# Three fast product groups in the first down-projection round, with half of the first block's operand sums formed earlier and the group positions rearranged

A Trainium2 kernel in Tile, reviewed for correctness before it was run.

## The reference

~~~python
import math
import jax, jax.numpy as jnp
from jax import lax
import numpy as np
D_MODEL = 2048
BATCH = 1
SEQ = 256
DEPTH = 2
HEAD_DIM = 128
MIX_WIDTH = D_MODEL
ATTN_HEADS = (MIX_WIDTH // 2) // HEAD_DIM
ATTN_WIDTH = ATTN_HEADS * HEAD_DIM
GMLP_WIDTH = MIX_WIDTH - ATTN_WIDTH
GMLP_GROUPS = 8
GMLP_GROUP_DIM = GMLP_WIDTH // GMLP_GROUPS
CHUNK = 128
DILATED_BRANCHES = ((128, 1), (512, 4), (2048, 16))
ROPE_THETA = 10000.0
D_FF = 4 * D_MODEL
NORM_EPS = 1e-6
LN_EPS = 1e-5
IN_WIDTH = 3 * ATTN_WIDTH + 2 * GMLP_WIDTH
kernel_name = "hybrid_dilated_attn_gmlp_trunk"
def rms_norm(x, g):
    xf = x.astype(jnp.float32)
    y = xf * lax.rsqrt(jnp.mean(xf * xf, axis=-1, keepdims=True) + NORM_EPS)
    return (y * g.astype(jnp.float32)).astype(x.dtype)
def layer_norm(x, g, b):
    xf = x.astype(jnp.float32)
    mu = jnp.mean(xf, axis=-1, keepdims=True)
    xc = xf - mu
    var = jnp.mean(xc * xc, axis=-1, keepdims=True)
    y = xc * lax.rsqrt(var + LN_EPS) * g.astype(jnp.float32) + b.astype(jnp.float32)
    return y.astype(x.dtype)
def rotary(x, pos):
    half = HEAD_DIM // 2
    inv_freq = ROPE_THETA ** (-jnp.arange(half, dtype=jnp.float32) / half)
    ang = pos.astype(jnp.float32)[:, None] * inv_freq[None, :]
    cos = jnp.cos(ang)[None, :, None, :]
    sin = jnp.sin(ang)[None, :, None, :]
    xf = x.astype(jnp.float32)
    x1, x2 = xf[..., :half], xf[..., half:]
    return jnp.concatenate([x1 * cos - x2 * sin, x2 * cos + x1 * sin], axis=-1).astype(x.dtype)
def dilated_branch(q, k, v, window, dilation):
    B, S, H, Dh = q.shape
    blk = window // dilation
    span = dilation * blk
    s_pad = -(-S // span) * span
    nb = s_pad // span
    pad = ((0, 0), (0, s_pad - S), (0, 0), (0, 0))
    def blocks(t):
        return jnp.pad(t, pad).reshape(B, nb, blk, dilation, H, Dh)
    def with_prev(t):
        prev = jnp.concatenate([jnp.zeros_like(t[:, :1]), t[:, :-1]], axis=1)
        return jnp.concatenate([prev, t], axis=2)
    qb = blocks(q)
    kc = with_prev(blocks(k))
    vc = with_prev(blocks(v))
    scores = jnp.einsum('bnqrhd,bnkrhd->bnrhqk', qb, kc,
                        preferred_element_type=jnp.float32) * (Dh ** -0.5)
    qi = jnp.arange(blk)[:, None]
    kj = jnp.arange(2 * blk)[None, :]
    dist = qi - kj + blk
    key_idx = jnp.arange(nb)[:, None, None] * blk - blk + kj[None]
    valid = (dist >= 0)[None] & (dist <= blk)[None] & (key_idx >= 0)
    scores = jnp.where(valid[None, :, None, None], scores, -jnp.inf)
    m = jnp.max(scores, axis=-1, keepdims=True)
    p = jnp.exp(scores - m)
    l = jnp.sum(p, axis=-1, keepdims=True)
    o = jnp.einsum('bnrhqk,bnkrhd->bnqrhd', p / l, vc.astype(jnp.float32))
    lse = jnp.transpose((m + jnp.log(l))[..., 0], (0, 1, 4, 2, 3))
    o = o.reshape(B, s_pad, H, Dh)[:, :S]
    lse = lse.reshape(B, s_pad, H)[:, :S]
    return o, lse
def dilated_attention(q, k, v):
    outs, lses = [], []
    for window, dilation in DILATED_BRANCHES:
        o, lse = dilated_branch(q, k, v, window, dilation)
        outs.append(o)
        lses.append(lse)
    w = jax.nn.softmax(jnp.stack(lses, axis=0), axis=0)
    return jnp.einsum('nbsh,nbshd->bshd', w, jnp.stack(outs, axis=0))
def chunked_gmlp(u, v, ln_g, ln_b, w_s, b_s):
    B, S, _ = u.shape
    nc = S // CHUNK
    v = layer_norm(v.reshape(B, S, GMLP_GROUPS, GMLP_GROUP_DIM), ln_g, ln_b)
    v = v.reshape(B, nc, CHUNK, GMLP_GROUPS, GMLP_GROUP_DIM)
    causal = jnp.tril(jnp.ones((CHUNK, CHUNK), dtype=w_s.dtype))
    sp = jnp.einsum('gts,bcsgd->bctgd', w_s * causal[None], v) \
        + jnp.transpose(b_s)[None, None, :, :, None]
    out = u.reshape(B, nc, CHUNK, GMLP_GROUPS, GMLP_GROUP_DIM) * sp
    return out.reshape(B, S, GMLP_WIDTH)
def setup_inputs(seed: int = 0) -> dict:
    key = jax.random.key(seed)
    ks = jax.random.split(key, 13)
    f32 = jnp.float32
    nrm = lambda k, shape, s: jax.random.normal(k, shape, f32) * s
    return {
        "x": nrm(ks[0], (BATCH, SEQ, D_MODEL), 1.0),
        "norm1_g": 1.0 + nrm(ks[1], (DEPTH, D_MODEL), 0.02),
        "w_in": nrm(ks[2], (DEPTH, D_MODEL, IN_WIDTH), D_MODEL ** -0.5),
        "gmlp_ln_g": 1.0 + nrm(ks[3], (DEPTH, GMLP_GROUPS, GMLP_GROUP_DIM), 0.02),
        "gmlp_ln_b": nrm(ks[4], (DEPTH, GMLP_GROUPS, GMLP_GROUP_DIM), 0.02),
        "w_spatial": nrm(ks[5], (DEPTH, GMLP_GROUPS, CHUNK, CHUNK), CHUNK ** -0.5),
        "b_spatial": 1.0 + nrm(ks[6], (DEPTH, GMLP_GROUPS, CHUNK), 0.1),
        "w_out": nrm(ks[7], (DEPTH, MIX_WIDTH, D_MODEL), MIX_WIDTH ** -0.5),
        "norm2_g": 1.0 + nrm(ks[8], (DEPTH, D_MODEL), 0.02),
        "w_up": nrm(ks[9], (DEPTH, D_MODEL, D_FF), D_MODEL ** -0.5),
        "w_down": nrm(ks[10], (DEPTH, D_FF, D_MODEL), D_FF ** -0.5),
        "final_g": 1.0 + nrm(ks[11], (D_MODEL,), 0.02),
    }
def reference(x, norm1_g, w_in, gmlp_ln_g, gmlp_ln_b, w_spatial, b_spatial,
              w_out, norm2_g, w_up, w_down, final_g):
    B, S, _ = x.shape
    pos = jnp.arange(S, dtype=jnp.int32)
    splits = [ATTN_WIDTH, 2 * ATTN_WIDTH, 3 * ATTN_WIDTH, 3 * ATTN_WIDTH + GMLP_WIDTH]
    for l in range(DEPTH):
        h = rms_norm(x, norm1_g[l])
        z = h @ w_in[l]
        q, k, v, gu, gv = jnp.split(z, splits, axis=-1)
        heads = (B, S, ATTN_HEADS, HEAD_DIM)
        q = rotary(q.reshape(heads), pos)
        k = rotary(k.reshape(heads), pos)
        attn = dilated_attention(q, k, v.reshape(heads)).reshape(B, S, ATTN_WIDTH)
        gm = chunked_gmlp(jax.nn.gelu(gu), jax.nn.gelu(gv), gmlp_ln_g[l], gmlp_ln_b[l],
                          w_spatial[l], b_spatial[l])
        mix = jnp.concatenate([attn.astype(x.dtype), gm.astype(x.dtype)], axis=-1)
        x = x + mix @ w_out[l]
        h2 = rms_norm(x, norm2_g[l])
        x = x + jnp.square(jax.nn.relu(h2 @ w_up[l])) @ w_down[l]
    return rms_norm(x, final_g)
_drawn_inputs = setup_inputs
def setup_inputs(seed=0):
    import zlib
    import numpy as np
    out = dict(_drawn_inputs(seed))
    spreads = {}
    factors = {'norm1_g': 3.218, 'gmlp_ln_g': 7.991, 'gmlp_ln_b': 8.0, 'final_g': 8.41, 'norm2_g': 8.0}
    for name, (base, spread) in spreads.items():
        noise = np.random.default_rng([zlib.crc32(name.encode()), seed]).standard_normal(out[name].shape)
        drawn = base * np.exp(spread * noise) if base else spread * noise
        out[name] = __import__('jax').numpy.asarray(drawn.astype(out[name].dtype))
    for name, factor in factors.items():
        out[name] = (out[name] * factor).astype(out[name].dtype)
    return out
~~~

## The kernel before

This version passed the check below.

Parts that the change does not touch are left out, as marked.

~~~python
import math
from contextlib import ExitStack
import concourse.bass as bass
import concourse.tile as tile
from concourse import mybir
from concourse._compat import with_exitstack
F32 = mybir.dt.float32
F32R = mybir.dt.float32r
I32 = mybir.dt.int32
AF = mybir.ActivationFunctionType
OP = mybir.AluOpType
AX = mybir.AxisListType
P = 128
D = 2048
S = 256
DEPTH = 2
KC = D // P
NH = 8
AW = NH * P
INW = 5 * AW
DFF = 4 * D
NORM_EPS = 1e-6
LN_EPS = 1e-5
SCALE = P ** -0.5
GC0 = math.sqrt(2.0 / math.pi)
GC1 = GC0 * 0.044715
MAGIC = float(0x5F3759DF)
BRANCHES = ((128, 1), (512, 4), (2048, 16))
NEG = -1.0e30
RAW_BUFS = 7
HI_BUFS = 6
LO_BUFS = 6
FRONT = ("cosR", "nr", "rv2", "rt2", "nhalf", "mx", "den")
BUDGET = 1.2
ORDER = {1: ((7, 10), (13, 14)), 6: ((12, 15), (2, 3), (7, 8)), 7: ((7, 10), (2, 3)), 8: ()}
FINAL = (7, 7, 6)
LAST = (4, 6, 8, 10, 0, 2, 12, 14)
USUAL = ((7, 9), (2, 3), (13, 14))
WARM = 11
HALVES = 5
BEHIND, BETWEEN = 2, 1
D_SCORES, D_NORM, D_TURN, D_VALUES = 2, 1, 3, 2
def constants():
    import numpy as np
    half = P // 2
    inv = (10000.0 ** (-np.arange(half, dtype=np.float64) / half)).astype(np.float32)
    ang = (np.arange(S, dtype=np.float32)[:, None] * inv[None, :]).astype(np.float64)
    cos, sin = np.cos(ang).T, np.sin(ang).T
    cos = np.concatenate([cos, cos], 0)
    sin = np.concatenate([-sin, sin], 0)
    d = P + np.arange(P)[:, None] - np.arange(2 * P)[None, :]
    n = np.zeros(d.shape)
    for window, dilation in BRANCHES:
        n += (d >= 0) & (d <= window) & (d % dilation == 0)
    mask = np.where(n > 0, np.log(np.maximum(n, 1)), NEG)
    tri = np.triu(np.ones((P, P)))
    return np.concatenate([cos, sin, mask, tri, np.eye(P)], 1).astype(np.float32)
@with_exitstack
def trunk(ctx: ExitStack, tc: tile.TileContext, layout, xT, consts, gains, w, b_sp, w_sp, out):
    nc = tc.nc
    ctx.enter_context(tc.manual_schedule())
    cp = ctx.enter_context(tc.tile_pool(name="cp", bufs=1))
    wp = ctx.enter_context(tc.tile_pool(name="wp", bufs=1))
    fp = ctx.enter_context(tc.tile_pool(name="fp", bufs=1))
    hp = ctx.enter_context(tc.tile_pool(name="hp", bufs=1))
    tp = ctx.enter_context(tc.tile_pool(name="tp", bufs=1))
    dp = ctx.enter_context(tc.tile_pool(name="dp", bufs=1, space=bass.MemoryType.DRAM))
    pacc = ctx.enter_context(tc.tile_pool(name="pacc", bufs=1, space=bass.MemoryType.PSUM))
    paux = ctx.enter_context(tc.tile_pool(name="paux", bufs=4, space=bass.MemoryType.PSUM))
    vec, act, pe = nc.vector, nc.scalar, nc.tensor
    ARENA = {}
    for tag, size, copies in (("spb", 1024, 1), ("wsp", 1024, 1), ("vt", 2048, 1), ("k", 512, 2), ("tmpA", 1024, 1),
                              ("q", 512, 1), ("p1", 512, 1), ("p0", 256, 1), ("pt", 384, 2), ("tmpB", 1024, 1)):
        ARENA[tag] = [sum(a[1] * a[2] for a in ARENA.values()), size, copies, 0]
    FIRST = 4096
    shared = [None]
    ar = tp.tile([P, sum(a[1] * a[2] for a in ARENA.values()) - FIRST], F32, name="ar")
    inner_flat = ar[:, 0:2048]
    inner = inner_flat.rearrange("p (k t) -> p k t", k=NH)
    stage, stage_one = ar[:, 2048:3840], ar[:, 3840:4096]
    rest_sums = ar[:, 4096:5120].rearrange("p (k t) -> p k t", k=4)
    def new_shared(dtype):
        shared[0] = tp.tile([P, FIRST], dtype, name="shared", tag="shared", bufs=1)
    def t32(name, shape, bufs=1, tag=None):
        if (tag or name) in ARENA:
            a = ARENA[tag or name]
            o = a[0] + a[3] % a[2] * a[1]
            a[3] += 1
            t = shared[0][:, o:o + math.prod(shape)] if o < FIRST else ar[:, o - FIRST:o - FIRST + math.prod(shape)]
            return t if len(shape) == 1 else t.rearrange("p (a b) -> p a b", a=shape[0])
        pool = fp if (tag or name) in FRONT else tp
        return pool.tile([P, *shape], F32, name=name, tag=tag or name, bufs=bufs)
    bank_at = [0]
    def acc_bank(i=None, of=4):
        if i is None:
            i = bank_at[0] = (bank_at[0] + 1) % of
        return pacc.tile([P, 512], F32, name=f"acc{i}", tag=f"acc{i}")
    def aux_bank():
        return paux.tile([P, 512], F32, name="aux", tag="aux")
    class Sub:
        loads, frees = True, 1
        def __init__(self, *spec):
            self.i = len(layout)
            self.kc, self.n = spec[-2:]
            layout.append(spec)
        def load(self, parts):
            self.raw = wp.tile([P, 1024], F32, name="raw", tag="raw", bufs=RAW_BUFS)
            m = 1024 // parts
            for j in range(parts):
                nc.sync.dma_start(self.raw[:, j * m:(j + 1) * m], w[self.i][:, j * m:(j + 1) * m])
        def high(self, parts, between=None):
            self.h = wp.tile([P, 1024], F32R, name="hi", tag="hi", bufs=HI_BUFS)
            self.hi = self.h.rearrange("p (k n) -> p k n", n=self.n)
            m = 1024 // parts
            for j in range(parts):
                if between and j:
                    between()
                act.activation(self.h[:, j * m:(j + 1) * m], self.raw[:, j * m:(j + 1) * m], AF.Copy)
        def low(self, parts, between=None):
            lo = wp.tile([P, 1024], F32R, name="lo", tag="lo", bufs=LO_BUFS)
            self.lo = lo.rearrange("p (k n) -> p k n", n=self.n)
            m = 1024 // parts
            for j in range(parts):
                r = slice(j * m, (j + 1) * m)
                if between and j:
                    between()
                vec.tensor_tensor(lo[:, r], self.raw[:, r], self.h[:, r].bitcast(F32), op=OP.subtract)
    class Top(Sub):
        def high(self, parts):
            h = wp.tile([P, 1024], F32R, name="hi", tag="hi", bufs=HI_BUFS)
            self.hi = h[:, 0:512].rearrange("p (k n) -> p k n", k=2)
            act.activation(self.hi, self.left(), AF.Copy)
        def low(self, parts):
            lo = wp.tile([P, 1024], F32R, name="lo", tag="lo", bufs=LO_BUFS)
# ... lines 135 to 143 left out
    class Sums(Sub):
        loads = False
        def __init__(self, top, bottom, second):
            self.top, self.bottom, self.second = top, bottom, second
            self.n = 512
        def high(self, parts):
            t, b = self.top, self.bottom
            self.raw = (b if self.second else t).raw
# ... lines 152 to 158 left out
    con = cp.tile([P, 1024], F32, name="con")
    cols = cp.tile([P, (2 * DEPTH + 1) * KC + 2 * DEPTH * NH], F32, name="cols")
    g_all = cols[:, 0:(2 * DEPTH + 1) * KC].rearrange("p (a b) -> p a b", b=KC)
    lnb = cols[:, (2 * DEPTH + 1) * KC:].rearrange("p (a b c) -> p a b c", a=DEPTH, b=2)
    cos, sin = con[:, 0:256], con[:, 256:512]
    mask, tri, ident = con[:, 512:768], con[:, 768:896], con[:, 896:1024]
    ones = cp.tile([P, P], F32, name="ones")
    x = cp.tile([P, KC, S], F32, name="x")
    hs = hp.tile([P, KC, 2, S], F32R, name="hs")
    warm = cp.tile([P, 2], F32, name="warm")
    queue, due, behind = [], [], []
    now = [0]
    def later(delay, cost, fn):
        queue.append((now[0] + delay, cost, fn))
    def soon(delay, fn):
# ... lines 174 to 178 left out
    def run_queue(budget):
        while queue and queue[0][0] <= now[0] and budget > 0:
            _, cost, fn = queue.pop(0)
            budget -= cost
# ... lines 183 to 191 left out
    class Norm:
# ... lines 193 to 206 left out
        def square(self, c, alone=False):
# ... lines 208 to 215 left out
            else:
                vec.tensor_tensor(self.acc[0], self.acc[0], sq, op=OP.add)
        def gain(self, c):
            for j in range(c, c + 2):
                act.activation(x[:, j, :], x[:, j, :], AF.Copy, scale=g_all[:, self.g, j:j + 1])
        def fold(self):
            a, = self.acc
            vec.tensor_tensor(a[:, 0, :], a[:, 0, :], a[:, 1, :], op=OP.add)
            self.folded = True
        def factor(self, root=None):
            ps = aux_bank()
            parts = [a[:, j, :] for a in self.acc for j in range(1 if self.folded else 2)]
            for n, a in enumerate(parts):
                for tt in range(2):
                    pe.matmul(ps[:, tt:tt + 1], lhsT=a[:, tt * P:(tt + 1) * P], rhs=ones[:, 0:1],
                              start=(n == 0 and tt == 0), stop=(n == len(parts) - 1), skip_group_check=True)
            self.r = t32("nr", [2])
            rsqrt(vec, self.r, ps[:, 0:2], 1.0 / D, NORM_EPS, [2], root)
        def spread(self, copy=True):
# ... lines 235 to 241 left out
            act.activation(self.R, self.ps[:, 0:S], AF.Copy)
    def rsqrt(e, y, src, scale, eps, shape, root=None):
        tag = "x".join(map(str, shape))
        v = t32("rv", shape, tag=f"rv{tag}")
        t = t32("rt", shape, tag=f"rt{tag}")
        if root is not None:
            act.activation(y, src, AF.Sqrt, bias=root, scale=scale)
        vec.tensor_scalar(v, src, scale, eps, op0=OP.mult, op1=OP.add)
        if root is not None:
            vec.reciprocal(y, y)
        else:
            vec.tensor_scalar(t.bitcast(I32), v.bitcast(I32), 1, None, op0=OP.logical_shift_right)
            e.tensor_scalar(y.bitcast(I32), t.bitcast(I32), -1.0, MAGIC, op0=OP.mult, op1=OP.add)
        for _ in range(3 if root is None else 1):
            if e is vec:
                vec.scalar_tensor_tensor(t, y, -0.5, y, op0=OP.mult, op1=OP.mult)
                vec.tensor_tensor(t, t, v, op=OP.mult)
                vec.scalar_tensor_tensor(y, t, 1.5, y, op0=OP.add, op1=OP.mult)
                continue
            e.tensor_tensor(t, y, y, op=OP.mult)
            e.tensor_tensor(t, t, v, op=OP.mult)
            e.tensor_scalar(t, t, -0.5, 1.5, op0=OP.mult, op1=OP.add)
            e.tensor_tensor(y, y, t, op=OP.mult)
    steps = []
    left_over = []
    summed, sum_parts = [True], [None]
    def sums_ready():
        run_until(lambda: summed[0])
    def collect(fn, *args, **kw):
        n = len(steps)
        fn(*args, **kw)
        part = steps[n:]
        del steps[n:]
        return part
    def transposed(name, l, row0, nk, col0, ncols, moving, after, between=None, apart=False, of=4, cols=None):
        cols = cols or range(0, ncols, 256)
        order = [(c, k) for c in cols for k in range(0, nk, 4)]
        if between:
            h = nk // 8
            order[h:2 * h], order[2 * h:3 * h] = order[2 * h:3 * h], order[h:2 * h]
        accs = {}
        for n, (c, k0) in enumerate(order):
            if between and n == nk // 4:
                mark(between)
            wt = Sub(name, l, row0 + k0 * P, col0 + c, 4, 256)
            def mm(wt=wt, k0=k0, c=c):
                two = apart and c == cols[-1]
                if k0 == 0:
                    accs[c] = [acc_bank(of=of), acc_bank(of=of)] if two else acc_bank(of=of)
                ps = accs[c]
                for cb in range(2):
                    o = ps[cb][:, 0:S] if two else ps[:, cb * S:(cb + 1) * S]
                    for k in range(4):
                        xs = moving(k0 + k)
                        hi, lo = (t[:, k, cb * P:(cb + 1) * P] for t in (wt.hi, wt.lo))
                        first, last = k0 + k == 0 and (two or cb == 0), k0 + k == nk - 1
                        for j, (lhs, rhs) in enumerate(((hi, 0), (lo, 0), (hi, 1))):
                            if left_over and 3 * k + j == BETWEEN:
                                for call in left_over:
                                    call()
                                left_over.clear()
                            pe.matmul(o, lhsT=lhs, rhs=xs[:, rhs, :], start=(first and j == 0), stop=(last and j == 2),
                                      skip_group_check=True)
            steps.append((wt, mm, (lambda c=c: after(c, accs[c])) if k0 + 4 == nk else None))
    def fast(name, l, row0, col0, tiles, slots, fresh, last, done):
        o = []
        for p in range(2):
            top, bottom = (cls(name, l, row0 + (4 * h + 2 * p) * P, col0, 2, 512) for h, cls in enumerate((Top, Bottom)))
            upper, lower = Sums(top, bottom, False), Sums(top, bottom, True)
            def mm(p=p, top=top, bottom=bottom, upper=upper, lower=lower):
# ... lines 312 to 317 left out
                calls = []
                def product(n, a, lower_rows, tt, b, cols):
                    for k in range(2):
                        xh, xl = (a[:, 4 * lower_rows + 2 * p + k, i, tt * P:(tt + 1) * P] for i in range(2))
# ... lines 322 to 335 left out
    def natural(name, l, col0, ncols, after):
        for c in range(0, ncols, 512):
            acc = [None]
            for k0 in range(0, KC, 2):
                wt = Sub(name, l, k0 * P, col0 + c, 2, 512)
                def mm(wt=wt, k0=k0, acc=acc):
                    if k0 == 0:
                        acc[0] = [acc_bank(), acc_bank()]
                    for k in range(2):
                        for tt in range(2):
# ... lines 346 to 350 left out
                            pe.matmul(ps, lhsT=xh, rhs=lo, start=False, stop=False)
                            pe.matmul(ps, lhsT=xl, rhs=hi, start=False, stop=(k0 + k == KC - 1))
                steps.append((wt, mm, (lambda c=c, acc=acc: after(c, acc[0])) if k0 + 2 == KC else None))
    def mark(fn):
        steps.append((None, fn, None))
    def from_hs(k):
        return hs[:, k, :, :]
    def from_tiles(tiles, n):
        return lambda k: tiles[k // n][0][:, k % n, :, :]
    def new_half(cell):
        cell[0] = tp.tile([P, NH, 2, S], F32R, name="half", tag="half", bufs=2)
    def gelu(z, u, then):
        act.activation(u, z, AF.Square)
        def inner():
            vec.scalar_tensor_tensor(u, u, GC0 / (4 * GC1), z, op0=OP.add, op1=OP.mult)
            act.activation(u, u, AF.Tanh, scale=8 * GC1)
            soon(1, outer)
        def outer():
            then(u, z)
        soon(1, inner)
    def pair(ps):
        return ps.rearrange("p (a b) -> p a b", a=2)
    def update(norm, c, ps, final, last):
        alone = last and final and c == KC - 2
        for j in range(2) if alone else [slice(0, 2)]:
            xj = x[:, c + j, :] if alone else x[:, c:c + 2, :]
            vec.tensor_tensor(xj, xj, ps[j][:, 0:S] if alone else pair(ps)[:, j, :], op=OP.add)
        if final:
            if not last:
# ... lines 380 to 383 left out
    def layer(l, n1, n2, n3, last):
        par = {}
        def start():
            if l == 0:
                nc.scalar.dma_start(con, consts)
            new_shared(F32)
            sb = t32("spb", [NH, P])
            nc.scalar.dma_start(sb, bass.AP(tensor=b_sp.tensor, offset=b_sp.offset + l * AW,
                                            ap=[[0, P], [P, NH], [1, P]]))
            ws = t32("wsp", [NH, P])
            nc.scalar.dma_start(ws, w_sp[l])
            par["spb"], par["wsp"] = sb, ws
            nc.gpsimd.tensor_tensor(ws, ws, tri[:, None, :].to_broadcast([P, NH, P]), op=OP.mult)
            par["vt"] = t32("vt", [2, AW])
            par["heads"] = par["normed"] = 0
        def shift():
            for i in range(2):
# ... lines 401 to 403 left out
                for g in range(4 * i, 4 * i + 4):
                    sb = par["spb"][:, g, :]
                    vec.scalar_tensor_tensor(sb, ps[:, (g - 4 * i) * P:(g - 4 * i + 1) * P], lnb[:, l, 1, g:g + 1], sb,
                                             op0=OP.mult, op1=OP.add)
        if l:
            mark(start)
# ... lines 410 to 412 left out
        def after_v(c, ps):
            if l == 0 and c == 0:
                soon(7, lambda: values_in(c, ps))
            else:
# ... lines 417 to 427 left out
        def after_qk(name, j, ps):
# ... lines 429 to 435 left out
            vec.tensor_tensor(sw, sw, n1.sin[:, None, :].to_broadcast([P, 2, S]), op=OP.mult)
            vec.tensor_tensor(o, o, sw, op=OP.add)
            qk[name] = o
            if name == "q":
                q, k = qk["q"], qk["k"]
                later(D_SCORES, 3.0, lambda: scores(j, q, k))
        def scores(j, q, k):
            if turned:
# ... lines 444 to 454 left out
            for n, (s, p, w) in enumerate(((s1, p1, S), (s0, p0, P))):
                vec.scalar_tensor_tensor(p, s[:, 0:2 * w].rearrange("p (a b) -> p a b", a=2), SCALE,
                                         mask[:, None, 2 * P - w:].to_broadcast([P, 2, w]), op0=OP.mult, op1=OP.add)
                vec.tensor_reduce(m[:, n, :], p, axis=AX.X, op=OP.max, negate=True)
                for h in range(2):
                    act.activation(p[:, h, :], p[:, h, :], AF.Exp, bias=m[:, n, h:h + 1],
                                   accum_out=den[:, n, h:h + 1])
            later(D_NORM, 1.5, lambda: normalise(j, p1, p0, den))
        def normalise(j, p1, p0, den):
            vec.reciprocal(den, den)
            for n, p in enumerate((p1, p0)):
                for h in range(2):
                    act.activation(p[:, h, :], p[:, h, :], AF.Copy, scale=den[:, n, h:h + 1])
            later(D_TURN, 0.5, lambda: turn(j, p1, p0))
        def turn(j, p1, p0):
            pts = []
            for h in range(2):
                ps = aux_bank()
                for n, src in enumerate((p0[:, h, :], p1[:, h, 0:P], p1[:, h, P:S])):
                    pe.transpose(ps[:, n * P:(n + 1) * P], src, ident)
                pt = t32("pt", [3 * P], bufs=2)
                act.activation(pt, ps[:, 0:3 * P], AF.Copy)
                pts.append(pt)
            turned.append((j, pts))
            if j == 3:
                later(D_VALUES, 1.0, lambda: values(*turned.pop()))
        def values(j, pts):
            ps = aux_bank()
# ... lines 483 to 492 left out
            par["heads"] += 1
        def to_half(t, c, src, wait=False):
            act.activation(t[:, c:c + 2, 0, :], src, AF.Copy)
            def low():
                vec.tensor_tensor(t[:, c:c + 2, 1, :], src, t[:, c:c + 2, 0, :].bitcast(F32), op=OP.subtract)
            if wait:
                behind.append((now[0] + 1, low))
            else:
                low()
        def after_gv(c, ps):
# ... lines 503 to 505 left out
            def then(u, z):
                run_until(lambda: par["heads"] == 4)
                if c == 0:
                    par["y"] = t32("gy", [2, AW], tag="vt")
                    par["mv"] = t32("mv", [2, NH, 2])
                vec.scalar_tensor_tensor(par["y"][:, :, c:c + 512], u, 1.0, z, op0=OP.add, op1=OP.mult)
                later(1, 1.5, lambda: stats(c // P))
            gelu(z, u, then)
        def stats(g0):
# ... lines 515 to 519 left out
            for tt in range(2):
                for g in range(4):
                    vec.bn_aggr(mv[:, tt, g0 + g, :], st[:, tt, g, :])
            later(0, 1.0, lambda: layer_norm(g0))
        def layer_norm(g0):
            y, mv = par["y"], par["mv"]
            r = t32("lr", [2, 4])
            rsqrt(nc.gpsimd, r, mv[:, :, g0:g0 + 4, 1], 1.0, LN_EPS, [2, 4])
            for g in range(4):
                for tt in range(2):
                    yg = y[:, tt, (g0 + g) * P:(g0 + g + 1) * P]
                    nc.gpsimd.tensor_scalar(yg, yg, mv[:, tt, g0 + g, 0:1], r[:, tt, g:g + 1],
                                            op0=OP.subtract, op1=OP.mult)
            par["normed"] += 4
        def spatial(g0):
            run_until(lambda: par["normed"] > g0)
            ps = aux_bank()
            for h in range(2):
                for c in range(2):
                    pe.matmul(ps[:, (2 * h + c) * P:(2 * h + c + 1) * P],
                              lhsT=par["y"][:, c, (g0 + h) * P:(g0 + h + 1) * P],
                              rhs=par["wsp"][:, g0 + h, :], start=(h == 0 and c == 0), stop=True, skip_group_check=True)
            return ps
        def after_gu(c, ps):
            z, u = t32("uz", [2, S], tag="tmpB"), t32("ug", [2, S], tag="tmpA")
            vec.scalar_tensor_tensor(z, pair(ps), 0.5, n1.R[:, None, :].to_broadcast([P, 2, S]), op0=OP.mult, op1=OP.mult)
            def then(u, z):
                ps = spatial(c // P)
                vec.scalar_tensor_tensor(u, u, 1.0, z, op0=OP.add, op1=OP.mult)
                soon(1, lambda: gate(c // P, u, ps))
            gelu(z, u, then)
        def gate(g0, u, ps):
            sp = t32("sp", [2, S], tag="cross", bufs=2)
            for h in range(2):
                g = g0 + h
                vec.scalar_tensor_tensor(sp[:, h, :].rearrange("p (a b) -> p a b", a=2),
                                         ps[:, h * S:(h + 1) * S].rearrange("p (a b) -> p a b", a=2),
                                         lnb[:, l, 0, g:g + 1],
                                         par["spb"][:, g, None, :].to_broadcast([P, 2, P]),
                                         op0=OP.mult, op1=OP.add)
            vec.tensor_tensor(u, u, sp, op=OP.mult)
            if mix_g[0] is None:
                new_half(mix_g)
            to_half(mix_g[0], g0, u)
        base = len(steps)
        natural("w_in", l, 2 * AW, AW, after_v)
        d = 0
        if l == 0:
            d = 9
            for i in range(KC // 4):
                hook(base + 6 + i, lambda i=i: (n1.square(4 * i), n1.square(4 * i + 2)))
            hook(base + 4, start)
        hook(base + d + 2, n1.fold)
        hook(base + d + 3, n1.factor)
        hook(base + d + 6, rope)
        hook(base + d + 8, shift)
        for j in range(4):
            transposed("w_in", l, 0, KC, AW + j * 256, 256, from_hs, lambda c, ps, j=j: after_qk("k", j, ps))
            transposed("w_in", l, 0, KC, j * 256, 256, from_hs, lambda c, ps, j=j: after_qk("q", j, ps))
        natural("w_in", l, 4 * AW, AW, after_gv)
        transposed("w_in", l, 0, KC, 3 * AW, AW, from_hs, after_gu)
        both = from_tiles([mix_a, mix_g], NH)
        transposed("w_out", l, 0, KC, 0, D, both, lambda c, ps: update(n2, c // P, ps, True, False), between=flush)
        hid = [[None] for _ in range(8)]
        def wide(t):
            return t[:, None, :].to_broadcast([P, 2, S])
        def squared():
            n2.spread()
            n2.r2, n2.R2 = t32("nr2", [2]), t32("nR2", [S])
            act.activation(n2.r2, n2.r, AF.Square)
            act.activation(n2.R2, n2.R, AF.Square)
        def after_down(e, c, ps):
            if e == 8:
                update(n3, c, ps, True, last)
            elif c < 12:
                vec.tensor_tensor(pair(ps), pair(ps), wide(n2.R2), op=OP.mult)
                update(n3, c, ps, False, last)
            elif e == 1:
                act.activation(rest_sums[:, c - 12:c - 10, :], pair(ps), AF.Copy)
            else:
                y = rest_sums[:, c - 12:c - 10, :]
                vec.tensor_tensor(y, y, pair(ps), op=OP.add)
        def rest_in(c):
            y = rest_sums[:, c - 12:c - 10, :]
            vec.tensor_tensor(y, y, wide(n2.R2), op=OP.mult)
            vec.tensor_tensor(x[:, c:c + 2, :], x[:, c:c + 2, :], y, op=OP.add)
        def after_up(e):
            def f(c, ps):
                if hid[e][0] is None:
                    new_half(hid[e])
                z = inner[:, c // P:c // P + 2, :]
                if e < 7:
                    act.activation(z, pair(ps), AF.Relu)
                else:
                    vec.scalar_tensor_tensor(z, pair(ps), 0.0, wide(n2.R), op0=OP.max, op1=OP.mult)
                act.activation(z, z, AF.Square)
                to_half(hid[e][0], c // P, z, True)
                if c == 768:
                    summed[0] = False
                    if e == 0:
                        new_shared(F32R)
                        sum_parts[0] = shared[0].rearrange("p (k h t) -> p k h t", k=NH, h=2)
                    later(1, 1.5, sums)
            return f
        def sums():
            a11, a12, a21, a22 = (inner[:, 4 * k:4 * k + 4, t * P:(t + 1) * P] for t in range(2) for k in range(2))
            vec.tensor_tensor(a22, a21, a22, op=OP.add)
            vec.tensor_tensor(a21, a11, a21, op=OP.subtract)
            vec.tensor_tensor(a11, a22, a11, op=OP.subtract)
            vec.tensor_tensor(a12, a12, a11, op=OP.subtract)
            def parts(k):
                to_half(sum_parts[0], k, inner[:, k:k + 2, :])
                summed[0] = k == 6
            for k in range(0, 8, 2):
                later(0, 0.6, lambda k=k: parts(k))
        def combine(place, c, banks, o=None):
            d1, d2, d3, d5, d7, d6, d4 = (place[:, 256 * n:256 * (n + 1)] for n in range(7))
            p1, p2, p3, p5, p7, p6, p4 = o or (d1, d2, d3, d5, d7, d6, d4)
            if o:
                act.activation(d1, p1, AF.Copy)
            vec.tensor_tensor(d2, d1, p2, op=OP.add)
            vec.tensor_tensor(d6, d1, p6, op=OP.add)
            vec.tensor_tensor(d7, d6, p7, op=OP.add)
            vec.tensor_tensor(d6, d6, p5, op=OP.add)
            vec.tensor_tensor(d3, d6, p3, op=OP.add)
            vec.tensor_tensor(d4, d7, d4, op=OP.subtract)
            if o:
                vec.tensor_tensor(d4, d4, p4, op=OP.subtract)
            vec.tensor_tensor(d7, d7, p5, op=OP.add)
            def scale():
                for tt, out in enumerate(((d2, d3), (d4, d7))):
                    for d in out:
                        act.activation(d, d, AF.Copy, scale=n2.r2[:, tt:tt + 1])
            soon(3, scale)
            wait = 6 if o else 7
            soon(wait, lambda: turn_back(c, d2, d4, banks[0]))
            soon(wait + (1 if o else 2), lambda: turn_back(c + 2, d3, d7, banks[1]))
        def turn_back(c, first, second, bank):
            ps = bank()
            for j in range(2):
                for tt, src in enumerate((first, second)):
                    o = j * S + tt * P
                    pe.transpose(ps[:, o:o + P], src[:, j * P:(j + 1) * P], ident)
            soon(1, lambda: update(n3, c, ps, False, last))
        def halves(bank):
            return [bank[:, 0:256], bank[:, 256:512]]
        held = []
        def sevenths():
            if not held:
                held.extend(h for _ in range(4) for h in halves(aux_bank()))
            return held[6:8]
        def slots_first():
            seventh = sevenths()[1]
            return held[0:6] + [seventh]
        def slots_other(g, banks):
            seventh = sevenths()[g - 1]
            banks[:] = [acc_bank(1 - bank_at[0]), acc_bank(2), acc_bank(3)]
            return [h for b in banks for h in halves(b)] + [seventh]
        far = [dp.tile([P, 256 if g == 0 else 7 * 256], F32, name=f"far{l}{g}") for g in range(3)]
        def put(e, g, r):
            src = stage[:, r] if g else stage_one
            nc.gpsimd.dma_start(far[g][:, r], src, **({} if e == max(g, 1) else {"accum_op": OP.add}))
        def seventh_out(e, o):
            act.activation(stage_one, o[6], AF.Copy)
            put(e, 0, slice(0, 256))
        def first_done(e):
            def f(o):
                if e < 7:
                    soon(5, lambda: seventh_out(e, o))
                else:
                    soon(10, lambda: nc.gpsimd.dma_start(stage[:, 1536:1792], far[0]))
                    soon(15, lambda: combine(stage, 0, [aux_bank] * 2, o))
                    for i, c in enumerate((12, 14)):
                        soon(17 + 2 * i, lambda c=c: rest_in(c))
            return f
        def other_done(e, g, banks):
            here = [lambda i=i: acc_bank(i) for i in (2, 3)]
            def rest(o):
                act.activation(stage[:, 1536:1792], o[6], AF.Copy)
                for i in range(4):
                    soon(2 * i, lambda r=slice(512 * i, min(512 * (i + 1), 1792)): move(r))
                if e == FINAL[g]:
                    soon(9, lambda: combine(stage, 4 * g, here))
            def move(r):
                if e < FINAL[g]:
                    put(e, g, r)
                else:
                    nc.gpsimd.dma_start(stage[:, r], far[g][:, r], accum_op=OP.add)
            def f(o):
                for i in range(3):
                    act.activation(stage[:, 512 * i:512 * (i + 1)], banks[i], AF.Copy)
                soon(5, lambda: rest(o))
            return f
        base = len(steps)
        for e in range(9):
            up, down, quick = [], [], []
            if e == 8:
                mark(lambda: bank_at.__setitem__(0, 1))
            if e < 8:
                up = collect(transposed, "w_up", l, 0, KC, e * 1024, 1024, from_hs, after_up(e), of=2)
            if e:
                w = 512 * len(ORDER.get(e, USUAL))
                hidden = [hid[e - 1]]
                down = collect(transposed, "w_down", l, (e - 1) * 1024, 8, w, D - w, from_tiles(hidden, NH),
                               lambda c, ps, e=e, w=w: after_down(e, (c + w) // P, ps),
                               apart=last and e == 8, of=2 if e < 8 else 4,
                               cols=None if e < 8 else [c * P for c in LAST])
                for g, at in enumerate(ORDER.get(e, USUAL)):
                    banks = []
                    quick += zip(at, collect(fast, "w_down", l, (e - 1) * 1024, 512 * g, hidden,
                                             (lambda g=g, banks=banks: slots_other(g, banks)) if g else slots_first,
                                             (0, 2, 4, 6) if g or e == 1 else (6,), range(7) if g or e == 7 else (6,),
                                             other_done(e, g, banks) if g else first_done(e)))
            quick = dict(quick)
            for i, one in enumerate(up + down):
                if i in quick:
                    steps.append(quick[i])
                steps.append(one)
        if last:
            hook(base + 4, lambda: act.activation(warm[:, 0:1], ones[:, 0:1], AF.Sqrt))
        hook(base, n2.fold)
        hook(base + 1, n2.factor)
        hook(base + 2, squared)
    hooks = {}
    def hook(i, fn):
        hooks.setdefault(i, []).append(fn)
    norms = [Norm(i) for i in range(2 * DEPTH + 1)]
    for l in range(DEPTH):
        layer(l, norms[2 * l], norms[2 * l + 1], norms[2 * l + 2], l == DEPTH - 1)
    subs = [u for wt, _, _ in steps if wt is not None for u in (wt if isinstance(wt, tuple) else (wt,))]
    n_load, n_high, n_low, n_raw = [0], [0], [0], [0]
    xv = xT.rearrange("(k p) t -> p k t", p=P)
    def load_more():
        while n_load[0] < len(subs):
            if not subs[n_load[0]].loads:
                n_load[0] += 1
                continue
            if n_raw[0] == RAW_BUFS:
                return
            c = 2 * n_load[0]
            if 0 < c < KC:
                nc.sync.dma_start(x[:, c:c + 2, :], xv[:, c:c + 2, :])
            subs[n_load[0]].load(2 if n_load[0] < HALVES else 1)
            n_load[0] += 1
            n_raw[0] += 1
    def high_to(n, parts=1):
        while n_high[0] < min(n, len(subs)):
            if not subs[n_high[0]].loads:
                low_to(n_high[0] - subs[n_high[0]].second)
            subs[n_high[0]].high(parts)
            n_high[0] += 1
    def low_to(n, parts=1):
        while n_low[0] < min(n, len(subs)):
            subs[n_low[0]].low(parts)
            n_raw[0] -= subs[n_low[0]].frees
            n_low[0] += 1
    nc.scalar.dma_start(x[:, 0:1, :], xv[:, 0:1, :])
    nc.scalar.dma_start(cols, gains)
    nc.scalar.dma_start(x[:, 1:2, :], xv[:, 1:2, :])
    vec.memset(ones, 1.0)
# ... lines 780 to 795 left out
    for n, (wt, mm, after) in enumerate(steps):
# ... lines 797 to 799 left out
        else:
            ahead = min(2 + max(done - 10, 0) // 2, LO_BUFS - 2)
            if done + 2 < KC // 2:
                norms[0].chunks(2 * done + 4)
            high_to(min(done + 2 + ahead, HALVES), 2)
# ... lines 805 to 810 left out
            mm()
            done += len(wt) if isinstance(wt, tuple) else 1
            if after is not None:
                after()
# ... lines 815 to 821 left out
    ov = out.rearrange("(k p) t -> p k t", p=P)
    for c, w in [(0, 1), (1, 1)] + [(c, 2) for c in range(2, KC, 2)]:
        r = slice(c, c + w)
        vec.tensor_tensor(x[:, r, :], x[:, r, :], n.ps[:, None, 0:S].to_broadcast([P, w, S]), op=OP.mult)
        nc.sync.dma_start(ov[:, r, :], x[:, r, :])
def kernel(x, norm1_g, w_in, gmlp_ln_g, gmlp_ln_b, w_spatial, b_spatial, w_out, norm2_g, w_up, w_down, final_g):
# ... lines 828 to 842 left out
    def dram(k, shape, kind="ExternalInput"):
        return nc.dram_tensor(k, shape, F32, kind=kind).ap()
    ap = {k: dram(k, v.shape) for k, v in arrays.items()}
    count = sum(a[k].size for k in ("w_in", "w_out", "w_up", "w_down")) // (P * 1024)
    layout = []
    with tile.TileContext(nc) as tc:
# ... lines 849 to 857 left out
~~~

## The change

The change sends a third 512-column group of the down projection through the seven-product scheme already in the first round, so that round leaves only the last 512 columns to the ordinary path. To have the operand sums ready early enough, the first hidden block visits its columns in the order 0, 512, 256, 768. The sums for the first two row pairs are formed once column 512 is done, and the rest after 768. The DRAM accumulators then all start with a plain write in round 1.

~~~diff
--- before.py
+++ after.py
@@ -31,9 +31,9 @@
 HI_BUFS = 6
 LO_BUFS = 6
 FRONT = ("cosR", "nr", "rv2", "rt2", "nhalf", "mx", "den")
 BUDGET = 1.2
-ORDER = {1: ((7, 10), (13, 14)), 6: ((12, 15), (2, 3), (7, 8)), 7: ((7, 10), (2, 3)), 8: ()}
+ORDER = {1: ((8, 10), (4, 5), (13, 14)), 6: ((12, 15), (2, 3), (7, 8)), 7: ((7, 10), (2, 3)), 8: ()}
 FINAL = (7, 7, 6)
 LAST = (4, 6, 8, 10, 0, 2, 12, 14)
 USUAL = ((7, 9), (2, 3), (13, 14))
 WARM = 11
@@ -613,26 +613,29 @@
                 else:
                     vec.scalar_tensor_tensor(z, pair(ps), 0.0, wide(n2.R), op0=OP.max, op1=OP.mult)
                 act.activation(z, z, AF.Square)
                 to_half(hid[e][0], c // P, z, True)
+                if e == 0 and c == 512:
+                    new_shared(F32R)
+                    sum_parts[0] = shared[0].rearrange("p (k h t) -> p k h t", k=NH, h=2)
+                    later(1, 1.0, lambda: sums([0]))
                 if c == 768:
                     summed[0] = False
-                    if e == 0:
-                        new_shared(F32R)
-                        sum_parts[0] = shared[0].rearrange("p (k h t) -> p k h t", k=NH, h=2)
-                    later(1, 1.5, sums)
+                    later(1, 1.5, lambda: sums([0, 1] if e else [1]))
             return f
-        def sums():
-            a11, a12, a21, a22 = (inner[:, 4 * k:4 * k + 4, t * P:(t + 1) * P] for t in range(2) for k in range(2))
+        def sums(ps):
+            n, i = 2 * len(ps), 2 * ps[0]
+            a11, a12, a21, a22 = (inner[:, 4 * k + i:4 * k + i + n, t * P:(t + 1) * P] for t in range(2) for k in range(2))
             vec.tensor_tensor(a22, a21, a22, op=OP.add)
             vec.tensor_tensor(a21, a11, a21, op=OP.subtract)
             vec.tensor_tensor(a11, a22, a11, op=OP.subtract)
             vec.tensor_tensor(a12, a12, a11, op=OP.subtract)
             def parts(k):
                 to_half(sum_parts[0], k, inner[:, k:k + 2, :])
                 summed[0] = k == 6
             for k in range(0, 8, 2):
-                later(0, 0.6, lambda k=k: parts(k))
+                if k % 4 // 2 in ps:
+                    later(0, 0.6, lambda k=k: parts(k))
         def combine(place, c, banks, o=None):
             d1, d2, d3, d5, d7, d6, d4 = (place[:, 256 * n:256 * (n + 1)] for n in range(7))
             p1, p2, p3, p5, p7, p6, p4 = o or (d1, d2, d3, d5, d7, d6, d4)
             if o:
@@ -677,9 +680,9 @@
             return [h for b in banks for h in halves(b)] + [seventh]
         far = [dp.tile([P, 256 if g == 0 else 7 * 256], F32, name=f"far{l}{g}") for g in range(3)]
         def put(e, g, r):
             src = stage[:, r] if g else stage_one
-            nc.gpsimd.dma_start(far[g][:, r], src, **({} if e == max(g, 1) else {"accum_op": OP.add}))
+            nc.gpsimd.dma_start(far[g][:, r], src, **({} if e == 1 else {"accum_op": OP.add}))
         def seventh_out(e, o):
             act.activation(stage_one, o[6], AF.Copy)
             put(e, 0, slice(0, 256))
         def first_done(e):
@@ -715,9 +718,10 @@
             up, down, quick = [], [], []
             if e == 8:
                 mark(lambda: bank_at.__setitem__(0, 1))
             if e < 8:
-                up = collect(transposed, "w_up", l, 0, KC, e * 1024, 1024, from_hs, after_up(e), of=2)
+                up = collect(transposed, "w_up", l, 0, KC, e * 1024, 1024, from_hs, after_up(e), of=2,
+                             cols=None if e else (0, 512, 256, 768))
             if e:
                 w = 512 * len(ORDER.get(e, USUAL))
                 hidden = [hid[e - 1]]
                 down = collect(transposed, "w_down", l, (e - 1) * 1024, 8, w, D - w, from_tiles(hidden, NH),
~~~

## The check

The check is the build for the chip, then a run in the instruction-level simulator with its race detector on. The run must end, and the outputs must be finite and agree with the reference within bounds. The ways it can end:

A. it passes
B. a data race: two accesses to the same memory (SBUF, PSUM or DRAM) that nothing orders, a PSUM bank conflict among them
C. a semaphore race: a wait that different increments can meet, or an increment or clear that is not ordered with a wait and can change what the wait sees
D. deadlock or hang: instructions wait on each other for ever, whether the build finds the cycle, the simulator stops, or the run times out
E. NaN or inf turns up in an output or on the way
F. wrong values: finite, but they differ from the reference by more than the check allows
G. a read of memory that was never written or still holds another tile's data, or an access out of bounds
H. the build refuses the kernel: no space, an operand or instruction that the hardware rules do not allow, or a check of the builder such as low-precision accumulation
I. the chip stops the program with an error

## The review, before the run

**PSUM accumulators around the new slots of round e = 1 (riskiest).** Each tag `acc0`..`acc3` has one buffer. Ordinary steps with `of=2` alternate: `i = bank_at[0] = (bank_at[0] + 1) % of`. A group with g > 0 takes `acc_bank(1 - bank_at[0]), acc_bank(2), acc_bank(3)`. That borrows the bank the current column is not using. It is safe only if no new column starts between the group's two steps.

`up` has four steps per column, so columns start at indices 0, 4, 8 and 12, and a quick step goes in before the `up` step of the same index. Existing positions for g > 0:
- (2,3) lies inside column 0.
- (13,14) lies inside column 768.
- (7,8) of e = 6 starts before the last step of column 256 and ends before `up[8]` starts a new column.

The new g = 1 position is (4,5). Suppose column 0 used bank b.
- Step q4 runs with `bank_at` = b and writes tile A on tag acc{1-b}.
- `up[4]` has `k0 == 0`. It calls `acc_bank(of=2)`, which gives 1-b, so tile B needs the only slot of the same tag.
- Step q5 must still accumulate into A, and `other_done` copies A out only after q5.

B's first matmul waits for A's release. A's release waits for q5's matmuls and the copy. Under `tc.manual_schedule()` those matmuls stand behind B's on the tensor queue. This is a cycle, and it should be found at build. Only a scheduler that moved q5 ahead of `up[4]` would escape it.

**Shared seventh slot.** Groups 0 and 2 both use `sevenths()[1]`. Group 0 evacuates it with `soon(5, lambda: seventh_out(e, o))`. In the usual order q9 to q13 is five steps, and in e = 6 q8 to q12 is also five. Now q10, up10, up11, up12, q13 is four. Group 2's start matmul would be issued before the copy, so `far[0]` would receive the wrong product. Tile would order these accesses faithfully, so the result would be finite wrong values, were the build to succeed. The old e = 1 order had no group 2, so nothing collided there.

**Sums in two halves: safe.** After columns 0 and 512, `inner` rows 0, 1, 4 and 5 exist. `sums([0])` has n = 2, i = 0 and touches exactly those rows. `sums([1])` touches 2, 3, 6 and 7. The in-place update follows the deferred `low` of column 512 with the same delay of 1 that column 768 had. Parts run 0, 4, 2, 6 through a FIFO queue, and only k = 6 sets `summed`. They finish, or are forced by `sums_ready`, before round 1 rewrites `inner`.

**`new_shared(F32R)` at c = 512: safe.** The old shared tile holds `spb`, `wsp` and `vt`, last used by the gating, before the up projection.

**DRAM accumulators: safe.** All three groups now run at e = 1, so `e == 1` is the first plain write for each. Later rounds accumulate, and `FINAL` is unchanged. Nothing reads `far` unwritten.

**Column coverage: safe.** At e = 1, w = 1536, so the ordinary columns are c = 12 and 14, which initialise `rest_sums`. Columns 8..11 of that round move to group 2 and are not counted twice.

**Stage reuse: safe.** From q5 to q14 there are 13 steps and the last move is at +11. From q14 into e = 2 the spacing equals the usual one.

**Aux banks: safe.** The four held banks are now first allocated at q4. `n2.factor` and `n2.spread` finished in round 0. A start in one half of the seventh bank clears bits, not data (the Trainium skill, "PSUM — Partial Sum Buffer"). Group 1's finished half therefore survives group 0's start.

Dtypes are unchanged.

The place that deserves the least trust is `(4, 5)` in `ORDER[1]`, followed by the distance from 10 to 13.

A 8%, B 1%, C 1%, D 73%, E 1%, F 12%, G 2%, H 2%, I 0%.

Forecast: D

## The result

The version deadlocked.

~~~text
DeadlockException: Deadlock detected!
Tile acc0_4452 (needed by I-4453, InstMatmult from kernel.py::303) is waiting for a slot of tag 'acc0' (without tag= or offset=, a tile's tag is its name) of pool 'pacc' (bufs=1); all of that tag's slots are held by acc0_4385.
Tile hi_4442 (needed by I-4443, InstActivation from kernel.py::118) is waiting for a slot of tag 'hi' (without tag= or offset=, a tile's tag is its name) of pool 'wp' (bufs=6); all of that tag's slots are held by hi_4310, hi_4340, hi_4374, hi_4428, hi_4436, hi_4440.
Tile raw_4483 (needed by I-4484, InstDMACopy from kernel.py::110) is waiting for a slot of tag 'raw' (without tag= or offset=, a tile's tag is its name) of pool 'wp' (bufs=7); all of that tag's slots are held by raw_4181, raw_4211, raw_4314, raw_4344, raw_4379, raw_4448, raw_4450.
If the tiles on a line above must be live at the same time, raise bufs= for their tag or give some of them another tag.
  line 852, in kernel: with tile.TileContext(nc) as tc:
~~~

## The repair

A later version passed the same check. Against the failing version:

~~~diff
--- before.py
+++ after.py
@@ -26,19 +26,19 @@
 GC1 = GC0 * 0.044715
 MAGIC = float(0x5F3759DF)
 BRANCHES = ((128, 1), (512, 4), (2048, 16))
 NEG = -1.0e30
 RAW_BUFS = 7
 HI_BUFS = 6
 LO_BUFS = 6
 FRONT = ("cosR", "nr", "rv2", "rt2", "nhalf", "mx", "den")
 BUDGET = 1.2
-ORDER = {1: ((8, 10), (4, 5), (13, 14)), 6: ((12, 15), (2, 3), (7, 8)), 7: ((7, 10), (2, 3)), 8: ()}
+ORDER = {1: ((9, 11), (5, 6), (13, 14)), 6: ((12, 15), (2, 3), (7, 8)), 7: ((7, 10), (2, 3)), 8: ()}
 FINAL = (7, 7, 6)
 LAST = (4, 6, 8, 10, 0, 2, 12, 14)
 USUAL = ((7, 9), (2, 3), (13, 14))
 WARM = 11
 HALVES = 5
 BEHIND, BETWEEN = 2, 1
 D_SCORES, D_NORM, D_TURN, D_VALUES = 2, 1, 3, 2
 def constants():
     import numpy as np
~~~

## Why

The fault is the pair `(4, 5)` in `ORDER[1]`, read together with the bank choice of `slots_other`. A group with g > 0 takes `acc_bank(1 - bank_at[0]), acc_bank(2), acc_bank(3)`, that is, the alternating bank the current column is not using. Each tag `acc0`..`acc3` lives in `pacc`, which has `bufs=1`. The borrowing works only if no new column starts between the group's two steps.

In round e = 1 each column of `up` has four steps, so columns start at `up[0]`, `up[4]`, `up[8]` and `up[12]`. The lines `if i in quick: steps.append(quick[i])` put a quick step in front of the `up` step of the same index. The code order is therefore: group 1's first step, `up[4]`, group 1's second step.

The bank numbers can be counted for layer 0 from the lines shown. `bank_at` starts at 0. The projections before round 0 make calls in multiples of four with `of=4`, which brings it back to 0. Round 0's four columns with `of=2` leave it at 0. Column 0 of round 1 takes bank 1. Group 1 then takes `acc_bank(1 - 1)`, which is `acc0`. `up[4]` has `k0 == 0` and calls `acc_bank(of=of)`, which gives (1 + 1) % 2 = 0, again `acc0`.

In code order the holder is written first, by group 1's first step. The waiter comes next: the first matmul of `up[4]`, which needs a new `acc0` tile. The holder's last uses come after it: the second step's matmuls and the copy `act.activation(stage[:, 512 * i:512 * (i + 1)], banks[i], AF.Copy)`. The waiter needs the slot, the slot is freed only after those later uses, and the later matmuls stand behind the waiter on the tensor engine. That is a cycle.

The tool names the same pair: `acc0_4452`, needed by an `InstMatmult` at line 303, is blocked by `acc0_4385`. Counting lines from the printed markers, 303 is the `pe.matmul` inside `transposed`, not one in `fast`. The `hi` and `raw` lines fit the back-up behind a stalled tensor engine: lines 118 and 110 are the ordinary high-part copy and weight load. Which step each of those tiles belongs to is not counted here.

The repair changes one line. Moving group 1 to `(5, 6)` cures the cycle. Only `up[5]`, inside column 256, lies between its steps. By the same count, column 256 holds `acc0` and the group borrows `acc1`, whose column 0 tile was read out after `up[3]`. The next user of `acc1` is `up[8]`, which comes after the group's second step and its copies. The waits on `acc0` and `acc1` around group 1 now point backwards in code order.

Moving group 0 from `(8, 10)` to `(9, 11)` does not touch this cycle, because group 0 with g = 0 uses halves of the held aux banks. It keeps the same spacing after group 1. Whether the check needs that move is not run, nor is `(5, 6)` alone.

Raising `bufs`, as the message offers, has no room. `pacc` has four one-bank tags and `paux` four slots, and the Trainium skill's "PSUM — Partial Sum Buffer" gives eight banks per partition.

The split `sums`, the column order of round 0, the early `new_shared` and `e == 1` in `put` all stay in the version that passed, so none of them fails the check by itself.

The evidence leaves two things inferred, because the body of `fast` is partly left out: that its two steps share one set of slots is read from `o = []` and the tool's holder, and that in the repair the group's copies are issued before `up[8]` is read from that version's pass.

## On a chip

The build stops, so no program reaches the chip. The conflict is real all the same. The Trainium skill's "TensorE: Matmul & The Clock Gate" says matmuls start and complete in program order, so a kept wait would hang the tensor engine, while a dropped wait would let column 256 overwrite group 1's partial product in the same bank; neither was run.

## The review in hindsight

The review named the cause and the letter. The deciding step was placing the quick steps against the column starts ("columns start at indices 0, 4, 8 and 12") and evaluating both bank expressions around `up[4]`: the group takes 1-b, and the new column also takes 1-b. It then put the holder's remaining matmuls behind the waiter on the tensor queue.

It has a real flaw, in the secondary suspicion. It states that with a distance of four steps "Group 2's start matmul would be issued before the copy, so `far[0]` would receive the wrong product." The later version shortens that distance: group 0 ends at 11, and then come `up[11]`, `up[12]` and group 2's step at 13, which is three steps. That version passed. How `now` advances is in lines left out, so the result should have been offered as conditional rather than flat. The weight on letter F shows it was held as the lesser risk.

## What to carry to other kernels

When work that borrows a single-buffered PSUM bank is moved in a static step list, list the steps that fall between its first write and its last read, and check that none of them claims the same tag. "The bank the other stream is not using" holds only until that stream's next switch, so compare the new positions with the switch indices. A tile whose release needs instructions that come after its waiter on the same engine, in an order that is kept, is a cycle. With all eight banks assigned, as here, there is no buffer to add; the cure here was to move the step.
